# A change to a kernel

A Trainium2 kernel in raw Bass for eight cores. Each change is traced through the code before it is run; then its result is given, and at the end why.

## The inputs

From the reference program:

~~~python
D_MODEL = 1024
BATCH = 8
SEQ = 2048
DEPTH = 4
N_MIXERS = 3
N_A_LAYERS = (DEPTH + 2) // 3
N_B_LAYERS = (DEPTH + 1) // 3
N_C_LAYERS = DEPTH // 3
A_CHUNK = 128
A_GROUPS = 8
A_WIDTH = 3 * D_MODEL
A_GROUP_DIM = A_WIDTH // A_GROUPS
B_WIDTH = D_MODEL
B_WINDOWS = (2, 4, 8, 16)
B_GROUPS = len(B_WINDOWS)
B_GROUP_DIM = B_WIDTH // B_GROUPS
C_WIDTH = D_MODEL
C_KERNEL = 31
MLP_HIDDEN = 4 * D_MODEL
EPS = 1e-6
kernel_name = "interleaved_gmlp_pool_conformer_trunk"
def setup_inputs(seed: int = 0) -> dict:
    key = jax.random.key(seed)
    ks = iter(jax.random.split(key, 32))
    def nrm(shape, scale):
        return jax.random.normal(next(ks), shape, jnp.float32) * scale
    def gain(shape, noise=0.05):
        return 1.0 + nrm(shape, noise)
    na, nb, nc = N_A_LAYERS, N_B_LAYERS, N_C_LAYERS
    return {
        "x": nrm((BATCH, SEQ, D_MODEL), 1.0),
        "norm_mix": gain((DEPTH, D_MODEL)),
        "norm_mlp": gain((DEPTH, D_MODEL)),
        "norm_final": gain((D_MODEL,)),
        "a_w_in": nrm((na, D_MODEL, 2 * A_WIDTH), D_MODEL ** -0.5),
        "a_b_in": nrm((na, 2 * A_WIDTH), 0.01),
        "a_vn_g": gain((na, A_WIDTH)),
        "a_vn_b": nrm((na, A_WIDTH), 0.01),
        "a_w_s": nrm((na, A_GROUPS, A_CHUNK, A_CHUNK), A_CHUNK ** -0.5),
        "a_b_s": gain((na, A_GROUPS, A_CHUNK), 0.1),
        "a_w_out": nrm((na, A_WIDTH, D_MODEL), A_WIDTH ** -0.5),
        "b_w_in": nrm((nb, D_MODEL, B_WIDTH), D_MODEL ** -0.5),
        "b_w_grp": nrm((nb, B_GROUPS, B_GROUP_DIM, B_GROUP_DIM), B_GROUP_DIM ** -0.5),
        "b_b_grp": nrm((nb, B_GROUPS, B_GROUP_DIM), 0.01),
        "b_scale": gain((nb, B_WIDTH), 0.1),
        "b_w_out": nrm((nb, B_WIDTH, D_MODEL), B_WIDTH ** -0.5),
        "c_w_in": nrm((nc, D_MODEL, 2 * C_WIDTH), D_MODEL ** -0.5),
        "c_w_dw": nrm((nc, C_KERNEL, C_WIDTH), C_KERNEL ** -0.5),
        "c_b_dw": nrm((nc, C_WIDTH), 0.01),
        "c_ln_g": gain((nc, C_WIDTH)),
        "c_ln_b": nrm((nc, C_WIDTH), 0.01),
        "c_w_out": nrm((nc, C_WIDTH, D_MODEL), C_WIDTH ** -0.5),
        "m_w1": nrm((DEPTH, D_MODEL, MLP_HIDDEN), D_MODEL ** -0.5),
        "m_w2": nrm((DEPTH, MLP_HIDDEN, D_MODEL), MLP_HIDDEN ** -0.5),
    }
~~~

## The kernel

This version passes the check below. Parts that the changes do not touch are left out, as marked.

~~~python
import numpy as np
from contextlib import ExitStack
import concourse.bass as bass
import concourse.mybir as mybir
from concourse.bass_utils import run_bass_kernel_spmd
F32 = mybir.dt.float32
BF16 = mybir.dt.bfloat16
AF = mybir.ActivationFunctionType
ALU = mybir.AluOpType
D = 1024
KC = 8
AW = 3072
# ... lines 13 to 87 left out
class Marks:
# ... lines 89 to 96 left out
    def up(self, sem, *keys, by=1):
        n = self.count.get(sem, 0) + by
        self.count[sem] = n
        for key in keys:
            if self.silent and key in self.at:
                raise ValueError(f"marked twice: {key}")
            self.at[key] = (sem, n)
        return self.sems[sem], by
# ... lines 105 to 107 left out
class Engine:
# ... lines 109 to 112 left out
    def wait_ge(self, key):
        if key is None or self.marks.silent:
            return
        sem, n = self.marks.at[key]
        if self.seen.get(sem, 0) < n:
            self.seen[sem] = n
            self.e.wait_ge(self.marks.sems[sem], n)
class Ring:
# ... lines 121 to 124 left out
    def restart(self):
        self.order = list(range(self.n))
        self.held = [None] * self.n
    def take(self, use, among=None):
        slot = next(s for s in self.order if among is None or s in among)
        self.order.remove(slot)
        self.order.append(slot)
        old, self.held[slot] = self.held[slot], use
# ... lines 133 to 140 left out
def build_program():
# ... lines 142 to 164 left out
    sem_names = ["x_in%d" % i for i in range(10)] + ["pv_in", "consts", "invc", "banks", "stat_mm", "squares", "first_sq", "presum", "log", "inv_root",
                 "inv", "h", "mh", "relu", "hidden", "x_sum", "brow", "v_bias", "masked", "wmb", "gain_bias", "gelu_v", "v_stat",
                 "aggr", "v_root", "v_inv", "v_norm", "gelu_u", "gate", "gated", "bsp", "halo", "p", "sums", "pooled", "grp",
                 "sig", "glu", "yT", "clear", "spread", "spread_p", "toep0", "toep1", "conv", "conv2", "acc", "shifted", "mean_sq", "mean", "var", "cinv", "cent", "z", "scaled"]
# ... lines 169 to 173 left out
    up = mark.up
# ... lines 175 to 196 left out
    m_rstd = [m_rs01[:, 0, :], m_rs01[:, 1, :], m_rs23[:, 0, :], m_rs23[:, 1, :]]
    with ExitStack() as ph:
        a_S = sb("a_S", (128, ACJ, 128), F32, ph)
        a_v = sb("a_v", (128, 4, AW), BF16, ph)
        a_wmb = sb("a_wmb", (128, 8, 128), BF16, ph)
        a_brow = sb("a_brow", (128, AW), BF16, ph)
        a_uT = sb("a_uT", (128, ACJ, 512), BF16, ph)
        a_gt = [sb(f"a_gt{i}", (128, 512), F32, ph) for i in range(2)]
        a_stats = sb("a_stats", (128, 4, 6, 6), F32, ph)
        a_mv = sb("a_mv", (128, 4, 2), F32, ph)
        a_sdv = sb("a_sdv", (128, 4), F32, ph)
        a_nmr = sb("a_nmr", (128, 4), F32, ph)
    uTf = a_uT[:].rearrange("p a b -> p (a b)")
    def f32_view(lo):
        return uTf[:, lo * 512:(lo + 4) * 512].bitcast(F32).rearrange("p (g t) -> p g t", g=8)
    a_wst, a_wmf, a_bsb = f32_view(0), f32_view(4), f32_view(8)
    a_bvr = uTf[0:1, 12 * 512:18 * 512]
    with ExitStack() as ph:
        b_pext = [sb(f"b_pext{i}", (128, KC, 528), F32, ph) for i in range(2)]
        b_tA = sb("b_tA", (128, KC, 528), F32, ph)
        b_tB = sb("b_tB", (128, 6, 528), F32, ph)
        b_pooled = sb("b_pooled", (128, KC, 512), BF16, ph)
        b_bsp = sb("b_bsp", (128, 8), F32, ph)
        b_fx = sb("b_fx", (128, 2, 16), F32, ph)
    with ExitStack() as ph:
        c_reg = sb("c_reg", (128, 32768), BF16, ph)
        c_y = sb("c_y", (128, 2, 512), BF16, ph)
        c_sg = [sb(f"c_sg{i}", (128, 512), F32, ph) for i in range(2)]
        c_rs1 = sb("c_rs1", (128, 512), F32, ph)
    c_yT = [c_reg[:, 16384 + dc * 2048:16384 + (dc + 1) * 2048].rearrange("p (b c) -> p b c", c=32) for dc in range(KC)]
# ... lines 227 to 232 stand in the diff
    c_cT = [h[:].rearrange("p a b -> p (a b)").bitcast(F32) for h in hTp]
    last_sum = [None]
    first_sq = {}
    last_cm = {}
    bank_ring, w_ring, sq_ring, sd_ring = Ring(8), Ring(NSLOT), Ring(NSQ), Ring(2)
    def xs(kc, tt):
        return xT[:, kc, tt * 512:(tt + 1) * 512]
    def slot(r, use):
        return r.of.get(use, 0) if mark.silent else r.of[use]
    def bank(use):
        return banks[slot(bank_ring, use)]
# ... lines 244 to 249 stand in the diff
        return {0: ("s", l, 3, 23), 1: ("pooled", 3, 0), 2: ("cent", 1, 7)}[l % 3]
    def before(l, mlp):
        if mlp:
            return ("x", 7, 3, xv(l))
        return ("x", 7, 3, xv(l - 1, 3)) if l else None
    def pe_take(pe, use, among=None):
        i, old = bank_ring.take(use, among)
        if old is not None:
            pe.wait_ge(("drained", old))
        return banks[i]
    def pe_stat(pe, k):
        bk = pe_take(pe, ("stat", k))
        for kc in range(KC):
            pe.wait_ge(("sq", k, kc))
            keys = [("sq_taken", k, kc)] + ([("stat", k)] if kc == 7 else [])
            pe.e.matmul(bk[:], lhsT=onesm[:], rhs=sqb[slot(sq_ring, (k, kc))][:], start=(kc == 0), stop=(kc == 7)).then_inc(*up("stat_mm", *keys))
    def pe_stat_sum(pe, k):
        bk = pe_take(pe, ("stat", k))
        pe.wait_ge(("sum", k))
        pe.e.matmul(bk[:], lhsT=onesm[:], rhs=sqb[slot(sq_ring, (k, 7))][:], start=True, stop=True).then_inc(*up("stat_mm", ("sq_taken", k, 7), ("stat", k)))
    def pe_w1(pe, l, i, lo=0, hi=8):
        q, tt = UNITS[i]
        for fc in range(lo, hi):
            use = ("w1", l, 2 * q + fc // 4)
            bk = pe_take(pe, ("w1", l, i, fc))
            pe.wait_ge(("w", *use))
            pe.wait_ge(("mh", l, tt, 7))
            w = w_slot(use, 8)
            for kc in range(KC):
                mm = pe.e.matmul(bk[:], lhsT=w[:, kc, fc % 4 * 128:(fc % 4 + 1) * 128], rhs=h_all[tt][:, kc, :],
                                 start=(kc == 0), stop=(kc == 7))
            keys = [("w1", l, i, fc)] + ([("w_used", use)] if tt == 3 and fc % 4 == 3 else [])
            mm.then_inc(*up("banks", *keys))
    def pe_w2(pe, l, i):
        q, tt = UNITS[i]
        for dc in range(KC):
            if l == 3 and i == 15 and dc == 4:
                pe_stat(pe, ("f", 3, 2))
            bk = pe_take(pe, ("w2", l, i, dc))
            for fc in range(8):
# ... lines 290 to 292 left out
                mm = pe.e.matmul(bk[:], lhsT=w_slot(use, 4)[:, fc % 4, dc * 128:(dc + 1) * 128], rhs=m_aT[i % 2][:, fc, :],
                                 start=(fc == 0), stop=(fc == 7))
            keys = [("w2", l, i, dc)] + ([("w_used", ("w2", l, 2 * q + h)) for h in range(2)] if tt == 3 and dc == 7 else [])
# ... lines 296 to 310 left out
    def pe_mixer_a(pe, l):
        def bias_rows():
            for vp in range(6):
                bk = pe_take(pe, ("bv", l, vp))
                pe.wait_ge(("bvr", l))
                pe.e.matmul(bk[:], lhsT=onesm[0:1, :], rhs=a_bvr[:, vp * 512:(vp + 1) * 512], start=True, stop=True).then_inc(*up("banks", ("bv", l, vp)))
        def first_v():
            bks = [pe_take(pe, ("v", 0, 0, 0, c)) for c in range(4)]
            pe.wait_ge(("w", "wv", 0, 0, 0))
            w = w_slot(("wv", 0, 0, 0), 8)
            for kc in range(KC):
                pe.wait_ge(("h", 0, 0, kc))
                for c in range(4):
                    mm = pe.e.matmul(bks[c][:], lhsT=hTp[0][:, kc, c * 128:(c + 1) * 128], rhs=w[:, kc, :], start=(kc == 0), stop=(kc == 7))
                    if kc == 7:
                        mm.then_inc(*up("banks", ("v", 0, 0, 0, c), *([("w_used", ("wv", 0, 0, 0))] if c == 3 else [])))
        def v_part(tt):
            for vp in range(6):
                if tt == 0 and vp == 3:
                    for half in range(2):
                        bk = pe_take(pe, ("tr", l, half))
                        pe.wait_ge(("consts",))
                        pe.wait_ge(("wst", l))
                        for j in range(4):
                            tr = pe.e.transpose(out=bk[:, j * 128:(j + 1) * 128], in_=a_wst[:, half * 4 + j, :], identity=ident[:])
                        tr.then_inc(*up("banks", ("tr", l, half)))
                if tt == 0 and vp == 5:
                    for half in range(2):
                        bk = pe_take(pe, ("rs", l, half))
                        pe.wait_ge(("wmf", l, 1))
                        pe.e.matmul(bk[:], lhsT=onesf[:], rhs=a_wmf[:, half * 4:half * 4 + 4, :], start=True, stop=True).then_inc(
# ... lines 342 to 345 left out
                for c in range(4):
                    bk = pe_take(pe, ("v", l, tt, vp, c))
                    pe.wait_ge(("w", "wv", l, tt, vp))
                    pe.wait_ge(("h", l, tt, 7))
                    w = w_slot(("wv", l, tt, vp), 8)
                    for kc in range(KC):
                        mm = pe.e.matmul(bk[:], lhsT=hTp[tt % 2][:, kc, c * 128:(c + 1) * 128], rhs=w[:, kc, :], start=(kc == 0), stop=(kc == 7))
                    keys = [("v", l, tt, vp, c)] + ([("w_used", ("wv", l, tt, vp))] if c == 3 else [])
                    mm.then_inc(*up("banks", *keys))
        def u_group(tt, cj):
            bk = pe_take(pe, ("u", l, tt, cj))
            pe.wait_ge(("w", "wu", l, tt, cj // 4))
            pe.wait_ge(("h", l, tt, 7))
            w = w_slot(("wu", l, tt, cj // 4), 8)
            for kc in range(KC):
                mm = pe.e.matmul(bk[:], lhsT=w[:, kc, cj % 4 * 128:(cj % 4 + 1) * 128], rhs=hTp[tt % 2][:, kc, :], start=(kc == 0), stop=(kc == 7))
            keys = [("u", l, tt, cj)] + ([("w_used", ("wu", l, tt, cj // 4))] if cj % 4 == 3 else [])
            mm.then_inc(*up("banks", *keys))
        def s_group(tt, cj):
            bk = pe_take(pe, ("s", l, tt, cj))
            pe.wait_ge(("wmb", l))
            pe.wait_ge(("vn", l, tt, 3))
            for c in range(4):
                mm = pe.e.matmul(bk[:, c * 128:(c + 1) * 128], lhsT=a_v[:, c, cj * 128:(cj + 1) * 128], rhs=a_wmb[:, cj // 3, :], start=True, stop=True)
            mm.then_inc(*up("banks", ("s", l, tt, cj)))
        def o_part(tt):
            for dc in range(KC):
                bk = pe_take(pe, ("o", l, tt, dc))
                pe.wait_ge(("w", "wo", l, tt, dc // 2, 0))
                pe.wait_ge(("w", "wo", l, tt, dc // 2, 1))
                ws = [w_slot(("wo", l, tt, dc // 2, h), 16) for h in range(2)]
                for cj in range(ACJ):
                    pe.wait_ge(("gu", l, tt, cj))
                    mm = pe.e.matmul(bk[:], lhsT=ws[cj // 12][:, cj % 12, dc % 2 * 128:(dc % 2 + 1) * 128], rhs=a_uT[:, cj, :],
                                     start=(cj == 0), stop=(cj == 23))
                keys = [("o", l, tt, dc)] + ([("w_used", ("wo", l, tt, dc // 2, h)) for h in range(2)] if dc % 2 else [])
# ... lines 382 to 392 left out
        for tt in range(NT):
# ... lines 394 to 405 left out
    def pe_mixer_b(pe, l):
        def p_part(tt):
            for dc in range(KC):
                bk = pe_take(pe, ("p", tt, dc))
                pe.wait_ge(("w", "bi", tt, dc // 4))
                pe.wait_ge(("h", l, tt, 7))
                w = w_slot(("bi", tt, dc // 4), 8)
                for kc in range(KC):
                    mm = pe.e.matmul(bk[:], lhsT=w[:, kc, dc % 4 * 128:(dc % 4 + 1) * 128], rhs=hTp[tt % 2][:, kc, :], start=(kc == 0), stop=(kc == 7))
                keys = [("p", tt, dc)] + ([("w_used", ("bi", tt, dc // 4))] if dc % 4 == 3 else [])
# ... lines 416 to 420 left out
        def g_part(tt):
            wg = w_slot(("bg", tt), 16)
            for g in (3, 2, 1, 0):
                for ec in range(2):
                    bk = pe_take(pe, ("g", tt, g, ec))
                    pe.wait_ge(("w", "bg", tt))
                    pe.wait_ge(("pooled", tt, g))
                    for kk in range(2):
                        mm = pe.e.matmul(bk[:], lhsT=wg[:, g * 2 + kk, ec * 128:(ec + 1) * 128], rhs=b_pooled[:, 2 * g + kk, :], start=(kk == 0), stop=(kk == 1))
                    keys = [("g", tt, g, ec)] + ([("w_used", ("bg", tt))] if (g, ec) == (0, 1) else [])
                    mm.then_inc(*up("banks", *keys))
        def o_part(tt, h):
            for dc in range(4 * h, 4 * h + 4):
                bk = pe_take(pe, ("bo", tt, dc))
                pe.wait_ge(("w", "bo", tt, h))
                pe.wait_ge(("y2", tt, 0))
                w = w_slot(("bo", tt, h), 8)
                for kc in range(KC):
                    mm = pe.e.matmul(bk[:], lhsT=w[:, kc, dc % 4 * 128:(dc % 4 + 1) * 128], rhs=hTp[tt % 2][:, kc, :], start=(kc == 0), stop=(kc == 7))
                keys = [("bo", tt, dc)] + ([("w_used", ("bo", tt, h))] if dc % 4 == 3 else [])
                mm.then_inc(*up("banks", *keys))
        p_part(0)
        p_part(1)
        p_part(2)
        g_part(0)
        p_part(3)
        for tt in range(NT):
            o_part(tt, 0)
            if tt + 1 < NT:
                g_part(tt + 1)
            if tt == 2:
                pe_stat_sum(pe, ("m", l, 0))
            o_part(tt, 1)
# ... lines 454 to 465 stand in the diff
                    for kc in range(KC):
                        mm = pe.e.matmul(bk[:], lhsT=w[:, kc, dc % 4 * 128:(dc % 4 + 1) * 128], rhs=hTp[tt % 2][:, kc, :], start=(kc == 0), stop=(kc == 7))
                    mm.then_inc(*up("banks", (n, tt, dc)))
        def conv(dc):
            y = c_yT[dc]
            pe.wait_ge(("spread", dc, 1))
            pe.wait_ge(("spread", dc, 3))
            pe.wait_ge(("yT", 3, dc))
# ... lines 474 to 483 stand in the diff
                pe.wait_ge(("sq", (n, tt), dc))
                keys = [("sq_taken", (n, tt), dc)] + ([(n, tt)] if dc == 7 else [])
                pe.e.matmul(bk[:], lhsT=onesm[:], rhs=sqb[slot(sq_ring, ((n, tt), dc))][:], start=(dc == 0), stop=(dc == 7)).then_inc(
                    *up("stat_mm", *keys))
        def back01(tt):
            bm, bq = pe_take(pe, ("cm", tt + 2)), pe_take(pe, ("cq", tt + 2))
            bks = [pe_take(pe, ("co", tt, dc)) for dc in range(6)]
            for kc in range(KC):
                stat(bm, bq, tt + 2, kc)
                pe.wait_ge(("z", tt, kc))
                for dc in range(6):
                    pe.wait_ge(("w", "co", dc // 4))
                    w = w_slot(("co", dc // 4), 8)
                    mm = pe.e.matmul(bks[dc][:], lhsT=w[:, kc, dc % 4 * 128:(dc % 4 + 1) * 128], rhs=hTp[tt][:, kc, :], start=(kc == 0), stop=(kc == 7))
                    if kc == 7:
                        mm.then_inc(*up("banks", ("co", tt, dc)))
            back(tt, 6)
        def back(tt, first=0):
            for dc in range(first, KC):
                bk = pe_take(pe, ("co", tt, dc))
                pe.wait_ge(("z", tt, 7))
                w = w_slot(("co", dc // 4), 8)
                for kc in range(KC):
                    mm = pe.e.matmul(bk[:], lhsT=w[:, kc, dc % 4 * 128:(dc % 4 + 1) * 128], rhs=hTp[tt % 2][:, kc, :], start=(kc == 0), stop=(kc == 7))
                keys = [("co", tt, dc)] + ([("w_used", ("co", dc // 4))] if tt == 3 and dc % 4 == 3 else [])
                mm.then_inc(*up("banks", *keys))
# ... lines 510 to 523 stand in the diff
        pe_stat_sum(pe, ("m", l, 0))
        back(2)
        pe_w1(pe, l, 0, 4, 8)
        pe_stat_sum(pe, ("m", l, 1))
        back(3)
    def pe_program(e):
        pe = Engine(e, mark)
        pe.wait_ge(("consts",))
        for l in range(4):
            (pe_mixer_a, pe_mixer_b, pe_mixer_c)[l % 3](pe, l)
            pe_mlp(pe, l)
    def act_squares(act, k, tt, v):
        for kc in range(KC):
            i, old = sq_ring.take((k, kc))
            if old is not None:
                act.wait_ge(("sq_taken", *old))
            act.wait_ge(("x", kc, tt, v))
            act.e.activation(out=sqb[i][:], in_=xs(kc, tt), func=AF.Square).then_inc(*up("squares", ("sq", k, kc)))
    def act_inv(act, k, dst, free):
        act.wait_ge(("stat", k))
        act.wait_ge(free)
        act.e.activation(out=dst, in_=bank(("stat", k))[:], func=AF.Ln, bias=epst[:, 0:1], scale=1.0).then_inc(
            *up("log", ("log", k), ("drained", ("stat", k))))
        act.wait_ge(("log", k))
        act.e.activation(out=dst, in_=dst, func=AF.Exp, scale=-0.5).then_inc(*up("inv", ("inv", k)))
    def act_norm_inv(act, k):
        i, old = sd_ring.take(k)
        act_inv(act, k, sdb[i][:], ("sd_used", old) if old is not None else None)
    def act_norm(act, k, tt, v):
        act_squares(act, k, tt, v)
        act_norm_inv(act, k)
# ... lines 555 to 558 left out
    def act_w1(act, l, i, lo=0, hi=8):
        for fc in range(lo, hi):
# ... lines 561 to 585 left out
    def act_mixer_a(act, l):
        ia = l // 3
        bu = PCOLS[f"a_bu{ia}"]
        def v_part(tt):
            for vp in range(6):
# ... lines 591 to 593 left out
                for c in range(4):
                    act.wait_ge(("vb", l, tt, vp, c))
                    act.wait_ge(("s", l, tt - 1, 23) if tt else before(l, False))
# ... lines 597 to 626 left out
        for tt in range(NT):
# ... lines 628 to 643 left out
    def act_mixer_b(act, l):
        bs = PCOLS["b_scale"]
        def p_part(tt):
            for dc in range(KC):
                act.wait_ge(("p", tt, dc))
                act.wait_ge(("pooled", tt - 2, 0) if tt > 1 else before(l, False))
                act.wait_ge(("halo", tt - 1) if tt > 1 else None)
                act.e.activation(out=b_pext[tt % 2][:, dc, 16:528], in_=bank(("p", tt, dc))[:], func=AF.Copy).then_inc(
                    *up("p", ("pext", tt, dc), ("drained", ("p", tt, dc))))
                if (tt, dc) == (0, 5):
                    act_norm_inv(act, ("n", l, 2))
        def y_part(tt):
            for g in (3, 2, 1, 0):
                for ec in range(2):
                    oc = 2 * g + ec
                    act.wait_ge(("g", tt, g, ec))
                    act.wait_ge(("bsp",))
                    act.wait_ge(("bo", tt - 2, 7) if tt > 1 else ("p", tt + 2, 7))
                    keys = [("y2", tt, g)] if ec else []
                    act.e.activation(out=hTp[tt % 2][:, oc, :], in_=bank(("g", tt, g, ec))[:], func=AF.Identity, bias=b_bsp[:, oc:oc + 1],
                                     scale=pv[:, bs + oc:bs + oc + 1]).then_inc(*up("grp", ("drained", ("g", tt, g, ec)), *keys))
        p_part(0)
        act_squares(act, ("n", l, 3), 3, xv(l - 1, 3))
        p_part(1)
        act_norm_inv(act, ("n", l, 3))
        p_part(2)
        y_part(0)
        p_part(3)
        y_part(1)
        y_part(2)
        act_prep_squares(act, l, 0)
        y_part(3)
        act_prep_inv(act, l, 0)
        act_prep_squares(act, l, 1)
# ... lines 678 to 685 stand in the diff
                        act_squares(act, ("n", l, 3), 3, xv(l - 1, 3))
                act.wait_ge(("cg", tt, dc))
                act.wait_ge(("glu", tt, dc - 2) if dc > 1 else ("glu", tt - 1, dc + 6) if tt else before(l, False))
                act.e.activation(out=c_sg[dc % 2][:], in_=bank(("cg", tt, dc))[:], func=AF.Sigmoid).then_inc(
                    *up("sig", ("sig", tt, dc), ("drained", ("cg", tt, dc))))
# ... lines 691 to 698 stand in the diff
            for n, func in (("cm", AF.Identity), ("cq", AF.Square)):
                i, old = sq_ring.take(((n, tt), dc))
                if n == "cm" and dc == 7 and tt < 2:
                    last_cm[tt] = (i, old)
                    continue
                act.wait_ge(("sq_taken", *old))
                act.wait_ge(("acc_low" if tt < 2 else "acc", dc))
                act.e.activation(out=sqb[i][:], in_=c_acc(dc, tt), func=func, bias=pv[:, bd + dc:bd + dc + 1], scale=1.0).then_inc(
                    *up("squares", ("sq", (n, tt), dc)))
        def mean_square(tt):
            act.wait_ge(("cm", tt))
            act.wait_ge(("yT", 3, 7))
            act.e.activation(out=c_rs[tt], in_=bank(("cm", tt))[:], func=AF.Square).then_inc(*up("mean_sq", ("mean_sq", tt)))
        def moments(tt):
            act.wait_ge(("cm", tt))
            act.wait_ge(("cent", tt - 2, 7))
            act.e.activation(out=c_mean[tt % 2][:], in_=bank(("cm", tt))[:], func=AF.Copy).then_inc(*up("mean", ("drained", ("cm", tt))))
            act.wait_ge(("cq", tt))
            act.wait_ge(("nr", tt - 2, 7))
            act.e.activation(out=c_rs[tt % 2], in_=bank(("cq", tt))[:], func=AF.Copy).then_inc(*up("mean", ("mean", tt), ("drained", ("cq", tt))))
        def ln_inv(tt):
            act.wait_ge(("var", tt))
            act.e.activation(out=c_rs[tt % 2], in_=c_rs[tt % 2], func=AF.Ln, bias=epst[:, 0:1], scale=1.0).then_inc(*up("log", ("c_log", tt)))
            act.wait_ge(("c_log", tt))
            act.e.activation(out=c_rs[tt % 2], in_=c_rs[tt % 2], func=AF.Exp, scale=-0.5).then_inc(*up("cinv", ("cinv", tt)))
        def ln_chunk(tt, dc):
            act.wait_ge(("nr", tt, dc))
            act.wait_ge(("co", tt - 2, 7) if tt > 1 else ("acc", 7))
            act.e.activation(out=hTp[tt % 2][:, dc, :], in_=c_nr[dc % 2][:], func=AF.Silu, bias=pv[:, lb + dc:lb + dc + 1], scale=pv[:, lg + dc:lg + dc + 1]).then_inc(
                *up("z", ("z", tt, dc)))
# ... lines 729 to 740 stand in the diff
        mean_square(0)
        mean_square(1)
        ln_inv(0)
        ln_inv(1)
        for tt in range(2):
            for dc in range(KC):
                ln_chunk(tt, dc)
                stat(tt + 2, dc)
            moments(tt + 2)
        ln_inv(2)
        ln_inv(3)
        for dc in range(KC):
            ln_chunk(2, dc)
            if dc == 1:
                act_prep_squares(act, l, 0)
        act_prep_inv(act, l, 0)
        for dc in range(KC):
            ln_chunk(3, dc)
            if dc == 1:
                act_prep_squares(act, l, 1)
            if dc == 3:
                act_w1(act, l, 0, 0, 4)
        act_prep_inv(act, l, 1)
        act_w1(act, l, 0, 4, 8)
    def act_program(e):
        act = Engine(e, mark)
        act.wait_ge(("consts",))
        for l in range(4):
            (act_mixer_a, act_mixer_b, act_mixer_c)[l % 3](act, l)
            act_mlp(act, l)
# ... lines 771 to 786 left out
    def dve_after(dve, l, tt):
        if l < 3:
            dve_norm(dve, ("n", l + 1, tt), l + 1, tt, xv(l, 3), hTp[tt], ("w1", l, 14 + tt, 7))
# ... lines 790 to 797 left out
        keys = [("y", kc, tt)] + ([("sd_used", k)] if kc == 7 else [])
# ... lines 799 to 807 left out
    def dve_w1(dve, l, i, lo=0, hi=8):
        q, tt = UNITS[i]
        for fc in range(lo, hi):
            dve.wait_ge(("w1", l, i, fc))
            dve.wait_ge(("inv", ("m", l, tt)))
            dve.wait_ge(("aT", l, i, fc - 2) if fc > 1 else ("aT", l, i - 1, fc + 6) if i else mlp_free(l))
            dve.e.scalar_tensor_tensor(out=m_rl[fc % 2][:], in0=bank(("w1", l, i, fc))[:], scalar=0.0, in1=m_rstd[tt], op0=ALU.max, op1=ALU.mult).then_inc(
                *up("relu", ("rl", l, i, fc), ("drained", ("w1", l, i, fc))))
# ... lines 816 to 836 left out
    def dve_mixer_a(dve, l):
        ia = l // 3
        vg, vb = PCOLS[f"a_vng{ia}"], PCOLS[f"a_vnb{ia}"]
        def v_part(tt):
            for vp in range(6):
# ... lines 842 to 848 left out
                if tt == 0 and vp == 5:
                    dve.wait_ge(("bsb", l))
                    dve.wait_ge(("pv",))
                    for cj in range(ACJ):
                        g = cj // 3
                        dve.wait_ge(("rs", l, g // 4))
                        keys = {11: [("drained", ("rs", l, 0))], 23: [("drained", ("rs", l, 1)), ("S", l)]}.get(cj, [])
# ... lines 856 to 858 left out
                for c in range(4):
                    bk = bank(("v", l, tt, vp, c))
                    dve.wait_ge(("v", l, tt, vp, c))
                    dve.wait_ge(("brow", l, vp))
                    dve.e.tensor_tensor(out=bk[:], in0=bk[:], in1=a_brow[:, vp * 512:(vp + 1) * 512], op=ALU.add).then_inc(*up("v_bias", ("vb", l, tt, vp, c)))
# ... lines 864 to 903 left out
        for tt in range(NT):
# ... lines 905 to 919 left out
    def dve_mixer_b(dve, l):
# ... lines 921 to 945 left out
        def pool_group(tt, g):
            p, W, wn = b_pext[tt % 2], 528, B_WINDOWS[g]
            src = (b_tA[:, 0:2, :], b_tB[:, 0:2, :], b_tA[:, 4:6, :], b_tB[:, 4:6, :])[g]
            dve.wait_ge(("sum16", tt))
            dve.wait_ge(("g", tt - 1, 0, 1) if tt else None)
            dve.e.scalar_tensor_tensor(out=b_pooled[:, 2 * g:2 * g + 2, :], in0=src[:, :, 16:W], scalar=1.0 / wn, in1=p[:, 2 * g:2 * g + 2, 16:W],
                                       op0=ALU.mult, op1=ALU.subtract).then_inc(*up("pooled", ("pooled" if tt else "pooled_", tt, g)))
            if tt == 0:
# ... lines 954 to 956 left out
                dve.e.tensor_tensor(out=b_fx[:, :, 0:n], in0=src[:, :, 16:16 + n], in1=invc[:, 0:n].unsqueeze(1).broadcast_to([128, 2, n]), op=ALU.mult).then_inc(
                    *up("sums", ("fix", g)))
                dve.wait_ge(("fix", g))
                dve.wait_ge(("pooled_", 0, g))
                dve.e.tensor_tensor(out=b_pooled[:, 2 * g:2 * g + 2, 0:n], in0=b_fx[:, :, 0:n], in1=p[:, 2 * g:2 * g + 2, 16:16 + n], op=ALU.subtract).then_inc(
                    *up("pooled", ("pooled", 0, g), ("fixed", g)))
        dve.wait_ge(before(l, False))
        dve.e.tensor_tensor(out=b_bsp[:], in0=pv[:, bg:bg + 8], in1=pv[:, bs:bs + 8], op=ALU.mult).then_inc(*up("bsp", ("bsp",)))
        dve.e.memset(b_pext[0][:, :, 0:16], 0.0).then_inc(*up("halo", ("halo", 0)))
        dve_norm(dve, ("n", l, 2), l, 2, v0, hTp[0], ("p", 0, 7))
        for i in range(8):
            piece(0, i)
        dve_norm(dve, ("n", l, 3), l, 3, v0, hTp[1], ("p", 1, 7))
        for i in range(8):
            piece(1, i)
        for tt in range(NT):
            for i in range(8):
                if tt + 2 < NT:
                    piece(tt + 2, i)
                dve_add(dve, ("bo", tt, i), i, tt, xv(l))
            if tt in (1, 2):
                dve_prep(dve, l, tt - 1)
    def dve_mixer_c(dve, l):
        bd = PCOLS["c_bdw"]
        v0 = xv(l - 1, 3)
        def glu(tt, dc):
            dve.wait_ge(("ca", tt, dc))
            dve.wait_ge(("sig", tt, dc))
            dve.wait_ge(("yT", tt, dc - 2) if dc > 1 else ("yT", tt - 1, dc + 6) if tt else None)
            dve.e.tensor_tensor(out=c_y[:, dc % 2, :], in0=bank(("ca", tt, dc))[:], in1=c_sg[dc % 2][:], op=ALU.mult).then_inc(
                *up("glu", ("glu", tt, dc), ("drained", ("ca", tt, dc))))
# ... lines 988 to 1021 stand in the diff
            dve.e.tensor_tensor(out=c_rs[tt], in0=bank(("cq", tt))[:], in1=c_rs[tt], op=ALU.subtract).then_inc(*up("var", ("var", tt), ("drained", ("cq", tt))))
            dve.wait_ge(("sd_used", ("n", l, 3)))
            dve.e.tensor_copy(out=c_mean[tt][:], in_=bank(("cm", tt))[:]).then_inc(*up("var", ("mean", tt), ("drained", ("cm", tt))))
        def ln_head(tt):
            rs, tmp = c_rs[tt % 2], c_nr[0]
            dve.wait_ge(("mean", tt))
            dve.wait_ge(("z", 1, 7) if tt > 1 else None)
            dve.wait_ge(("var", tt - 1) if tt else None)
            dve.e.tensor_tensor(out=tmp[:], in0=c_mean[tt % 2][:], in1=c_mean[tt % 2][:], op=ALU.mult).then_inc(*up("var", ("mm", tt)))
            dve.wait_ge(("mm", tt))
            dve.e.tensor_tensor(out=rs, in0=rs, in1=tmp[:], op=ALU.subtract).then_inc(*up("var", ("var", tt)))
        def ln_chunk(tt, dc):
            nr = c_nr[dc % 2]
            dve.wait_ge(("acc", dc))
            dve.wait_ge(("mean", tt))
            dve.wait_ge(("var", tt | 1))
            dve.wait_ge(("z", tt, dc - 2) if dc > 1 else ("z", tt - 1, dc + 6) if tt else None)
            dve.e.scalar_tensor_tensor(out=nr[:], in0=c_acc(dc, tt), scalar=pv[:, bd + dc:bd + dc + 1], in1=c_mean[tt % 2][:],
                                       op0=ALU.add, op1=ALU.subtract).then_inc(*up("cent", ("cent", tt, dc)))
            dve.wait_ge(("cent", tt, dc))
            dve.wait_ge(("cinv", tt))
            dve.e.tensor_tensor(out=nr[:], in0=nr[:], in1=c_rs[tt % 2], op=ALU.mult).then_inc(*up("cent", ("nr", tt, dc)))
        def back(tt):
            for dc in range(KC):
                dve_add(dve, ("co", tt, dc), dc, tt, xv(l))
# ... lines 1047 to 1064 stand in the diff
                spread(dc + 2, 3)
        for tt in range(NT):
            if tt == 0:
                ln_head01(0)
                ln_head01(1)
            if tt == 2:
                ln_head(2)
                ln_head(3)
            for dc in range(KC):
                ln_chunk(tt, dc)
                if tt == 3 and dc == 3:
                    dve_w1(dve, l, 0, 0, 4)
                if tt and dc == (3 if tt == 3 else 1):
                    back(tt - 1)
            if tt == 1:
                dve_prep(dve, l, 0)
            if tt == 2:
                dve_prep(dve, l, 1)
        dve_w1(dve, l, 0, 4, 8)
        back(3)
    def dve_program(e):
        dve = Engine(e, mark)
        for l in range(4):
            (dve_mixer_a, dve_mixer_b, dve_mixer_c)[l % 3](dve, l)
            dve_mlp(dve, l)
    def load(pool, use, src):
        i, old = w_ring.take(use)
        if old is not None:
            pool.wait_ge(("w_used", old))
        pool.e.dma_start(out=ring[i][:, 0:src.shape[-1]], in_=src, max_dma_last_dim=8192).then_inc(*up("w_in%d" % i, ("w", *use), by=16))
    def sum_squares(pool, k):
        for kc in range(1, KC):
# ... lines 1097 to 1102 left out
            keys = [("sq_taken", k, kc), ("part", k, kc)] if kc < 7 else [("sum", k)]
# ... lines 1104 to 1107 left out
        last_sum[0] = ("sum", k)
    def pool_mlp(pool, l):
        for q in range(4):
            for h in range(2):
                load(pool, ("w1", l, 2 * q + h), dram["m_w1"][l, 2 * q + h])
# ... lines 1113 to 1127 left out
    def pool_mixer_a(pool, l):
# ... lines 1129 to 1137 left out
        if l == 3:
            pool.wait_ge(before(2, True))
        pool.e.dma_start(out=a_bvr, in_=dram["a_b_in"][ia:ia + 1, AW:2 * AW], max_dma_last_dim=8192).then_inc(*up("bv_in%d" % ia, ("bvr", l), by=16))
        v_part(0)
        for tt in range(NT):
# ... lines 1143 to 1163 left out
        def g_part(tt):
            load(pool, ("bg", tt), dram["b_w_grp"][0])
        p_part(0)
        p_part(1)
        p_part(2)
        g_part(0)
        p_part(3)
        for tt in range(NT):
            o_part(tt, 0)
            if tt == 3:
                sum_squares(pool, ("m", l, 0))
            if tt + 1 < NT:
                g_part(tt + 1)
            o_part(tt, 1)
    def pool_mixer_c(pool, l):
        for h in range(2):
            for n, o in (("ca", 0), ("cg", D)):
                load(pool, (n, h), dram["c_w_in"][0, o // 512 + h])
                if (n, h) != ("ca", 1):
                    sum_squares(pool, ("n", l, {("ca", 0): 0, ("cg", 0): 1, ("cg", 1): 2}[n, h]))
        i, old = w_ring.take(("toep", 0))
        pool.wait_ge(("w_used", old))
        for dc in range(KC):
            w_ring.of[("toep", dc)] = i
        def toep(dc):
            pool.wait_ge(("spread", dc - 2, 1) if dc > 1 else None)
            pool.wait_ge(("spread", dc - 2, 3) if dc > 1 else None)
            pool.e.dma_start(out=ring[i][:, dc % 2 * 2048:(dc % 2 + 1) * 2048], in_=dram["toep"][:, dc, :], max_dma_last_dim=8192).then_inc(
                *up("toep%d" % (dc % 2), ("toep", dc), by=16))
        def spread(dc, q):
# ... lines 1194 to 1206 stand in the diff
        for dc in range(KC):
            spread(dc, 0)
            spread(dc, 1)
            if dc + 2 < KC:
                toep(dc + 2)
        for h in range(2):
            load(pool, ("co", h), dram["c_w_out"][0, h])
    def pool_program(e):
        pool = Engine(e, mark)
        pool.e.memset(onesf[:], 1.0).then_inc(*up("consts", ("onesf",)))
        pool.e.memset(onesm[:], 1.0 / D).then_inc(*up("consts"))
        pool.e.memset(epst[:], EPS).then_inc(*up("consts"))
        pool.wait_ge(("onesf",))
        pool.e.affine_select(out=ident[:], in_=onesf[:], pattern=[[1, 128]], compare_op=ALU.is_equal, fill=0.0, base=0, channel_multiplier=-1).then_inc(
            *up("consts"))
        pool.e.affine_select(out=cmask[:], in_=onesf[:], pattern=[[1, 128]], compare_op=ALU.is_ge, fill=0.0, base=0, channel_multiplier=-1).then_inc(
            *up("consts", ("consts",)))
        for j in range(16):
            pool.e.memset(invc[:, j:j + 1], 1.0 / (j + 1)).then_inc(*up("invc", *([("invc",)] if j == 15 else [])))
        for l in range(4):
            (pool_mixer_a, pool_mixer_b, pool_mixer_c)[l % 3](pool, l)
            pool_mlp(pool, l)
    def sp_program(e):
        sp = Engine(e, mark)
        def load_x(tt, after):
            sp.wait_ge(after)
            n = 1 if tt else 2
            for h in range(2 * n):
                k = 4 // n
                sp.e.dma_start(out=xT[:, h * k:h * k + k, tt * 512:(tt + 1) * 512],
                               in_=dram["x"][h * k * 128:(h + 1) * k * 128, tt * 512:(tt + 1) * 512].rearrange("(kc p) s -> p kc s", p=128)).then_inc(
                    *up("x_in%d" % (tt * 2 + 2 + h if tt else h), *[("x", h * k + j, tt, 0) for j in range(k)], by=16))
        def spatial(l):
            ia = l // 3
            sp.wait_ge(before(2, True) if l else ("x", 7, 0, 0))
# ... lines 1242 to 1251 left out
        for tt in range(NT - 1):
# ... lines 1253 to 1259 left out
        for tt in range(NT):
# ... lines 1261 to 1294 left out
~~~

## The check

Each version is built for the chip and then run in the instruction-level simulator with its race detector on. The run must end, and the outputs must be finite and agree with the reference within bounds. A version can fail by a data race, a semaphore race, a deadlock, NaN or inf, wrong values, a read of memory that it has not written, or a refusal by the build. The simulator fills memory that was never written with NaN and refuses most reads of bytes that still belong to an earlier tile.

## Change 1, to the kernel above

~~~diff
--- before.py
+++ after.py
@@ -227,6 +227,7 @@
     c_regf = c_reg[:].bitcast(F32)
     c_low = c_regf[:, 0:8192].rearrange("p (t c s) -> p t c s", t=2, c=KC)
     c_up = c_regf[:, 8192:16384].rearrange("p (c t s) -> p c t s", c=KC, t=2)
+    c_tap = [c_reg[:, t * 8192 + 4096:t * 8192 + 8192].rearrange("p (a b) -> p a b", a=32) for t in range(2)]
     c_rs = [c_y[:].rearrange("p a b -> p (a b)").bitcast(F32), c_rs1[:]]
     c_mean = [sdb[0], sdb[1]]
     c_nr = c_sg
@@ -244,6 +245,14 @@
     def w_slot(use, a):
         s = ring[slot(w_ring, use)]
         return s[:].rearrange("p (a b) -> p a b", a=a)
+    def taps(n, dc):
+        return c_tap[n == "cg"] if dc in (0, 2) else w_slot((n, 1 - dc % 2), 32)
+    def taps_clear(n, dc):
+        return ("clear", n, 2 if dc in (0, 2) else 1 - dc % 2)
+    def cT(dc):
+        return c_cT[dc % 2 if dc > 4 else 0]
+    def cT_free(dc):
+        return {0: ("cg", 2, 7), 5: ("cg", 3, 7)}.get(dc, ("acc", dc - (2 if dc > 5 else 1)))
     def c_acc(dc, tt):
         return c_low[:, tt, dc, :] if tt < 2 else c_up[:, dc, tt - 2, :]
     def mlp_free(l):
@@ -454,12 +463,12 @@
         pe_stat_sum(pe, ("m", l, 1))
     LOW, HIGH = (0, 1, 2, 3), (4, 5, 6, 7)
     def pe_mixer_c(pe, l):
-        def glu(tt):
-            for dc in range(KC):
+        def glu(tt, lo=0, hi=KC, among=None):
+            for dc in range(lo, hi):
                 if tt < 2 and dc == 6:
                     pe_stat_sum(pe, ("n", l, tt + 2))
                 for n in ("ca", "cg"):
-                    bk = pe_take(pe, (n, tt, dc))
+                    bk = pe_take(pe, (n, tt, dc), among)
                     pe.wait_ge(("w", n, dc // 4))
                     pe.wait_ge(("h", l, tt, 7))
                     w = w_slot((n, dc // 4), 8)
@@ -474,10 +483,10 @@
             for j in range(4):
                 bk = pe_take(pe, ("cv", dc, j), LOW)
                 for c in range(8):
-                    w0, w1 = (w_slot((n, dc % 2), 32)[:, j * 8 + c, :] for n in ("ca", "cg"))
+                    w0, w1 = (taps(n, dc)[:, j * 8 + c, :] for n in ("ca", "cg"))
                     pe.e.matmul(bk[:, c * 64:(c + 1) * 64], lhsT=w0, rhs=y[:, :, j * 8 + c], start=True, stop=False)
                     mm = pe.e.matmul(bk[:, c * 64 + 1:(c + 1) * 64], lhsT=w1, rhs=y[:, 0:63, j * 8 + c], start=False, stop=True)
-                keys = [("w_used", (n, dc % 2)) for n in ("ca", "cg")] if j == 3 and dc > 5 else []
+                keys = [("w_used", (n, 1 - dc % 2)) for n in ("ca", "cg")] if j == 3 and dc > 5 else []
                 mm.then_inc(*up("banks", ("cv", dc, j), *keys))
         def stat(bm, bq, tt, dc):
             for bk, n in ((bm, "cm"), (bq, "cq")):
@@ -510,14 +519,17 @@
         glu(0)
         glu(1)
         glu(2)
-        glu(3)
-        held = [(pe_take(pe, ("cm", tt), HIGH), pe_take(pe, ("cq", tt), HIGH)) for tt in range(2)]
+        glu(3, 0, 4)
         for dc in range(KC + 2):
+            if dc < 4:
+                glu(3, 4 + dc, 5 + dc, HIGH)
             if dc < KC:
                 conv(dc)
-            if dc > 1:
+            if dc == 4:
+                held = [(pe_take(pe, ("cm", tt), HIGH), pe_take(pe, ("cq", tt), HIGH)) for tt in range(2)]
+            for done in {4: (0,), 5: (1, 2), 6: (3, 4)}.get(dc, (dc - 2,) if dc > 6 else ()):
                 for tt in range(2):
-                    stat(*held[tt], tt, dc - 2)
+                    stat(*held[tt], tt, done)
         back01(0)
         back01(1)
         pe_w1(pe, l, 0, 0, 4)
@@ -678,8 +690,8 @@
         act_prep_inv(act, l, 1)
     def act_mixer_c(act, l):
         bd, lg, lb = PCOLS["c_bdw"], PCOLS["c_lng"], PCOLS["c_lnb"]
-        def glu(tt):
-            for dc in range(KC):
+        def glu(tt, lo=0, hi=KC):
+            for dc in range(lo, hi):
                 if tt < 2 and dc == 7:
                     act_norm_inv(act, ("n", l, tt + 2))
                     if tt == 0:
@@ -691,8 +703,8 @@
         def evict(dc):
             for j in (0, 1):
                 act.wait_ge(("cv", dc, j))
-                act.wait_ge(("acc", dc - 2) if dc > 1 else ("cg", 2 + dc, 7))
-                act.e.activation(out=c_cT[dc % 2].rearrange("p (b c) -> p c b", c=32)[:, j * 8:(j + 1) * 8, :],
+                act.wait_ge(cT_free(dc))
+                act.e.activation(out=cT(dc).rearrange("p (b c) -> p c b", c=32)[:, j * 8:(j + 1) * 8, :],
                                  in_=bank(("cv", dc, j))[:].rearrange("p (c b) -> p c b", b=64), func=AF.Copy).then_inc(
                     *up("conv", ("cT", dc, j), ("drained", ("cv", dc, j))))
         def stat(tt, dc):
@@ -729,12 +741,14 @@
         glu(0)
         glu(1)
         glu(2)
-        glu(3)
+        glu(3, 0, 4)
         for dc in range(KC):
+            if dc < 4:
+                glu(3, 4 + dc, 5 + dc)
             evict(dc)
-            if dc > 0:
-                stat(0, dc - 1)
-                stat(1, dc - 1)
+            for done in {3: (0,), 4: (1, 2), 5: (3, 4)}.get(dc, (dc - 1,) if dc > 5 else ()):
+                stat(0, done)
+                stat(1, done)
         act.e.activation(out=warm[:], in_=epst[:], func=AF.Ln).then_inc(*up("log", ("warm",)))
         stat(0, 7)
         stat(1, 7)
@@ -988,34 +1002,36 @@
             dve.wait_ge(("glu", tt, dc))
             dve.e.transpose(out=c_yT[dc][:, tt * 16:(tt + 1) * 16, :].rearrange("p b c -> p (b c)"), in_=c_y[:, dc % 2, :]).then_inc(*up("yT", ("yT", tt, dc)))
         def clear(i):
-            dve.wait_ge(("cg", 3, 3 + 4 * i))
+            dve.wait_ge(("cg", 3, 3 + 4 * i) if i < 2 else before(l, False))
             for n in ("ca", "cg"):
-                dve.e.memset(w_slot((n, i), 32).rearrange("p a b -> p (a b)").bitcast(F32), 0.0).then_inc(*up("clear", ("clear", n, i)))
+                place = c_tap[n == "cg"] if i == 2 else w_slot((n, i), 32)
+                dve.e.memset(place.rearrange("p a b -> p (a b)").bitcast(F32), 0.0).then_inc(*up("clear", ("clear", n, i)))
         def spread(dc, q):
             lo, hi = 32 * q, 32 * q + 32
             for part, n in enumerate(("ca", "cg")):
                 dve.wait_ge(("toep", dc))
-                dve.wait_ge(("clear", n, dc % 2))
+                dve.wait_ge(taps_clear(n, dc))
                 dve.wait_ge(("cv", dc - 2, 3) if dc > 1 else None)
                 src = w_slot(("toep", dc), 4)[lo:hi, 2 * (dc % 2) + part, :].rearrange("p (c t) -> p c t", t=32)
                 keys = [("spread", dc, q)] if part else []
-                dve.e.tensor_copy(out=w_slot((n, dc % 2), 32)[lo:hi, :, lo:hi], in_=src).then_inc(*up("spread", *keys))
+                dve.e.tensor_copy(out=taps(n, dc)[lo:hi, :, lo:hi], in_=src).then_inc(*up("spread", *keys))
         def evict(dc):
             for j in (2, 3):
                 dve.wait_ge(("cv", dc, j))
-                dve.e.tensor_copy(out=c_cT[dc % 2].rearrange("p (b c) -> p c b", c=32)[:, j * 8:(j + 1) * 8, :],
+                dve.wait_ge(cT_free(dc))
+                dve.e.tensor_copy(out=cT(dc).rearrange("p (b c) -> p c b", c=32)[:, j * 8:(j + 1) * 8, :],
                                   in_=bank(("cv", dc, j))[:].rearrange("p (c b) -> p c b", b=64)).then_inc(
                     *up("conv2", ("cT", dc, j), ("drained", ("cv", dc, j))))
             dve.wait_ge(("cT", dc, 1))
             dve.wait_ge(("cT", dc, 3))
-            dve.e.transpose(out=c_low[:, :, dc, :], in_=c_cT[dc % 2][:, 0:1024]).then_inc(*up("acc", ("acc_low", dc)))
+            dve.e.transpose(out=c_low[:, :, dc, :], in_=cT(dc)[:, 0:1024]).then_inc(*up("acc", ("acc_low", dc)))
             if dc == 7:
                 dve.wait_ge(("acc_low", 7))
                 for tt in range(2):
                     dve.wait_ge(("sq_taken", *last_cm[tt][1]))
                     dve.e.tensor_scalar(out=sqb[last_cm[tt][0]][:], in0=c_acc(7, tt), scalar1=pv[:, bd + 7:bd + 8], scalar2=None, op0=ALU.add).then_inc(
                         *up("shifted", ("sq", ("cm", tt), 7)))
-            dve.e.transpose(out=c_up[:, dc, :, :].rearrange("p t s -> p (t s)"), in_=c_cT[dc % 2][:, 1024:2048]).then_inc(*up("acc", ("acc", dc)))
+            dve.e.transpose(out=c_up[:, dc, :, :].rearrange("p t s -> p (t s)"), in_=cT(dc)[:, 1024:2048]).then_inc(*up("acc", ("acc", dc)))
         def ln_head01(tt):
             dve.wait_ge(("cq", tt))
             dve.wait_ge(("mean_sq", tt))
@@ -1047,18 +1063,24 @@
         dve.wait_ge(before(l, False))
         for tt in range(NT):
             for dc in range(KC):
+                if (tt, dc) == (3, 4):
+                    break
                 glu(tt, dc)
-                if tt == 3 and dc == 4:
-                    clear(0)
-                if tt == 3 and dc == 6:
+                if (tt, dc) == (0, 1):
+                    clear(2)
+                if (tt, dc) == (2, 3):
                     spread(0, 2)
                     spread(0, 3)
             if tt < 2:
                 dve_norm(dve, ("n", l, tt + 2), l, tt + 2, v0, hTp[tt], ("cg", tt, 7))
-        clear(1)
-        spread(1, 2)
-        spread(1, 3)
         for dc in range(KC):
+            if dc < 4:
+                glu(3, 4 + dc)
+            if dc in (0, 3):
+                clear(dc // 3)
+            if dc == 0:
+                spread(1, 2)
+                spread(1, 3)
             evict(dc)
             if dc + 2 < KC:
                 spread(dc + 2, 2)
@@ -1194,13 +1216,14 @@
             lo, hi = 32 * q, 32 * q + 32
             for part, n in enumerate(("ca", "cg")):
                 pool.wait_ge(("toep", dc))
-                pool.wait_ge(("clear", n, dc % 2))
+                pool.wait_ge(taps_clear(n, dc))
+                pool.wait_ge(("sum", ("n", l, 3)))
                 pool.wait_ge(("cv", dc - 2, 3) if dc > 1 else None)
                 src = w_slot(("toep", dc), 4)[lo:hi, 2 * (dc % 2) + part, :].rearrange("p (c t) -> p c t", t=32)
                 keys = ([("spread", dc, q)] + ([("w_used", ("toep", 0))] if dc == 7 else [])) if part else []
                 if q == 0:
                     keys = keys[:1]
-                pool.e.tensor_copy(out=w_slot((n, dc % 2), 32)[lo:hi, :, lo:hi], in_=src).then_inc(*up("spread_p", *keys))
+                pool.e.tensor_copy(out=taps(n, dc)[lo:hi, :, lo:hi], in_=src).then_inc(*up("spread_p", *keys))
         toep(0)
         toep(1)
         sum_squares(pool, ("n", l, 3))
~~~

### Trace

1. Hunks in order.
 - Setup: `c_tap` is two views of `c_reg`, bf16 columns 4096..8191 and 12288..16383.
 - Helpers: `taps`, `taps_clear`, `cT`, `cT_free`.
 - PE `glu` gains `lo`, `hi`, `among`; `conv` reads `taps(n, dc)`; the `w_used` keys become `(n, 1 - dc % 2)`.
 - PE main loop: glu(3, 4..7) is interleaved with conv(0..3) on HIGH banks; `held` is taken at dc 4; the stats are delayed.
 - ACT: `glu` gains a range; `evict` uses `cT`/`cT_free`; the stats are delayed.
 - DVE: `clear(2)`, moved spreads, new waits in `evict`, a new loop.
 - Pool: `spread` uses `taps`/`taps_clear` and gains a wait on `("sum", ("n", l, 3))`.

2. Does `c_tap` overlap live bytes? `c_low` is f32 columns 0..8191 as (t, c, s), so t steps 8192 bf16 columns and c steps 1024. `c_tap[t]` is therefore `c_low[:, t, 4..7, :]`. The first write there as `c_low` is evict(4)'s first transpose. It follows waits on `("cT", 4, 1)` and `("cT", 4, 3)`, hence on cv(4). The last tap read is conv(2). The tensor engine page says matmuls start and complete in program order, so conv(2) is done by then. `c_yT` starts at column 16384, clear of both views. The overlap is harmless.

3. Who writes `c_tap` before conv(0) reads it? `clear(2)` memsets both views on DVE after glu(0,1), having waited on `before(l, False)`. The diagonal blocks come from spread(0, 0..1) on Pool and spread(0, 2..3) on DVE, each waiting on `("clear", n, 2)`. conv(0) waits on `("spread", 0, 1)` and `("spread", 0, 3)`. The 4096 bf16 columns view as 2048 f32, a legal memset in SBUF. Every byte is written first.

4. Which matrix goes where? dc 0 and 2 use `c_tap`. dc 1, 3, 5, 7 give 1 - 1 = 0, slots (ca,0) and (cg,0). dc 4 and 6 give 1 - 0 = 1, slots (ca,1) and (cg,1). The new `w_used` keys at dc 6 and 7 are (n,1) and (n,0), matching each slot's last reader. Slot 0's weights serve dc 0..3 of glu, and `clear(0)` waits on `("cg", 3, 3)`. Slot 1's serve dc 4..7, and `clear(1)` waits on `("cg", 3, 7)`. The map is consistent.

5. `cT`: dc 0..4 use `c_cT[0]` (hTp[0]), 5 and 7 use `c_cT[1]`, 6 uses `c_cT[0]`. Free keys: dc 0 waits on cg(2,7), the last reader of hTp[0]; dc 5 waits on cg(3,7), the last of hTp[1]; dc 1..4 wait on acc(dc-1); dc 6 on acc(4); dc 7 on acc(5). Each is the previous owner of that buffer. ACT and DVE both wait on it before writing. No overwrite here.

6. PE banks. conv stays in LOW. glu(3, 4..7) takes two HIGH banks per trip. Trips 0 and 1 reuse banks of earlier glu chunks; trips 2 and 3 reuse those of glu(3,4) and glu(3,5). Their drains come from ACT's sigmoid and DVE's multiply, which both engines issue before the corresponding evict. `held` at dc 4 needs glu(3,6) and glu(3,7) drained, which DVE issues in its trips 2 and 3. Banks alone make no cycle, provided DVE reaches those trips.

7. DVE order against its own waits. The `clear` semaphore is raised only by `clear`, twice per call, and mixer C runs once (l = 2). By trace order: `clear(2)` gives 1, 2; `clear(0)` gives 3, 4; `clear(1)` gives 5, 6. Now run the loop:
 - dc 0: glu(3,4); `if dc in (0, 3): clear(dc // 3)` gives clear(0); spread(1, 2) and spread(1, 3) need clear 0 (count 3, then 4), just issued on DVE; cg(3,3) is behind PE already. evict(0) needs cv(0,2..3). Then spread(2, 2..3), which need clear 2, toep(2) and cv(0,3). toep(2) follows Pool's spread(0,1) and DVE's spread(0,3), the latter issued at (2,3). This trip completes.
 - dc 1: glu(3,5), evict(1), spread(3, 2..3), which need clear 0, toep(3) and cv(1,3). This completes.
 - dc 2: glu(3,6), no clear, evict(2), then `if dc + 2 < KC:` calls spread(4, 2).

8. What does spread(4, 2) wait on? `dve.wait_ge(taps_clear(n, dc))` with dc = 4: 4 is not in (0, 2), so the key is `("clear", n, 1 - 4 % 2)` = `("clear", n, 1)`. For "ca" that is clear ≥ 5. Counts 5 and 6 come only from `clear(1)`, at `dc in (0, 3)` with dc = 3, the next trip of this same DVE stream. Does anything skip the wait? `Engine.wait_ge` returns early only for a None key or in the silent pass. In the real pass `self.seen` for `clear` on DVE is at most 4, from waits on clear 2 and clear 0, so the wait is emitted. The silent pass has recorded the key, so no lookup error stops it earlier.

9. So DVE stands at clear ≥ 5 with its own increment behind it. Could another engine supply it? Pool only waits on that key, in its own spread(4, 0); PE and ACT never raise `clear`. PE issues conv(2) and glu(3,7), conv(3) at most, then waits in conv(4) on `("spread", 4, 1)` and `("spread", 4, 3)`. Pool holds at spread(4, 0) for the same clear. ACT waits on acc(2) for its evict(3): evict(2) has already issued that, so it can pass and then stalls later. The stall is permanent. In the old text `clear(1)` stood before the loop and dc 4 used slot 0, cleared earlier still. The new slot swap makes dc 4 the first user of slot 1 while moving its clear to trip 3.

10. Remaining places. Pool's new `("sum", ("n", l, 3))` wait is on its own earlier instruction and blocks nothing. The ACT stats delayed to trips 3..5 wait on `acc_low` of 0..4, always from an earlier trip's evict on DVE; PE's matching stats come after `held`. The delayed order is the same on both sides (0; 1, 2; 3, 4; 5; ...). No race shows up before trip 2 in the lines printed; the bodies of `sum_squares` and of `dve_norm` are left out and not judged.

11. Weighing. The tap placement, the reuse of hTp and the bank split each close. The fault met first is the DVE wait on `("clear", "ca", 1)` in spread(4, 2), one loop trip ahead of its only producer on the same in-order queue. It holds on every schedule. The forecast is a deadlock in mixer C, with DVE, Pool and PE all held at dc 4.

Verdict before the run: it deadlocks (chance of passing: 2 in 100).

### Result

The version deadlocked.

~~~text
DeadlockException: Deadlock detected!
simulate(): machine quiescent with 5 timeline(s) still parked — deadlock:
  Core 0: DVE waits for an instruction of its own.
  Core 0: DVE is stuck at I-7749 (EventSemaphore, just before kernel.py:1017): clear (Sem149) is 4 and must be >= 5. DVE I-7762 (Memset, kernel.py:1008) would add 1, but comes 13 instructions after this wait, on the same engine; 1 more instruction would add to it.
  Core 0: ACT is stuck at I-3060 (EventSemaphore, just before kernel.py:707): banks (Sem113) is 1018 and must be >= 1019. PE I-20517 (Matmult, kernel.py:488) would add 1, but comes 19 instructions after I-20498, where PE is stuck; 889 more instructions would add to it.
  Core 0: SP is stuck at I-63 (EventSemaphore, just before kernel.py:1265): x_sum (Sem125) is 320 and must be >= 352. DVE I-7882 (TensorTensor, kernel.py:799) would add 1, but comes 133 instructions after I-7749, where DVE is stuck; 319 more instructions would add to it.
  Core 0: PL is stuck at I-837 (EventSemaphore, just before kernel.py:1226): clear (Sem149) is 4 and must be >= 5. DVE I-7762 (Memset, kernel.py:1008) would add 1, but comes 13 instructions after I-7749, where DVE is stuck; 1 more instruction would add to it.
  Core 0: PE is stuck at I-20498 (EventSemaphore, just after kernel.py:488): spread_p (Sem151) is 16 and must be >= 20. PL I-839 (TensorCopy, kernel.py:1226) would add 1, but comes 2 instructions after I-837, where PL is stuck; 15 more instructions would add to it.
~~~

## Trying a fix

Steps 7 to 9 found this fault. The message confirms it: DVE is stuck at clear (Sem149) 4, needing 5, in `spread(4, 2)`, and its own Memset, 13 instructions later, belongs to `clear(1)` in trip 3. Pool waits for that count; PE needs Pool's spread_p of 20.

~~~diff
--- before.py
+++ after.py
@@ -1077,10 +1077,11 @@
             if dc < 4:
                 glu(3, 4 + dc)
-            if dc in (0, 3):
-                clear(dc // 3)
             if dc == 0:
+                clear(0)
                 spread(1, 2)
                 spread(1, 3)
             evict(dc)
+            if dc == 2:
+                clear(1)
             if dc + 2 < KC:
                 spread(dc + 2, 2)
~~~

`clear(1)` now precedes `spread(4, 2)`. Its wait for `("cg", 3, 7)` needs only PE's step after conv(2), whose HIGH banks hold chunk 5, drained in trip 1, so no cycle forms. Both weight slots have had their last read by then, and the order of `clear` counts stays the same. The remaining risk is a hidden fault in the delayed stats or in left-out lines; the printed waits for taps, hTp and banks close. Chance of passing: 88 in 100.

The patched version passed the check.

The run confirms that `clear(1)` after `evict(2)` lets mixer C finish and that no second fault shows; it does not test the new hunks one by one, and the patched version was not run on a chip. The patch cures the fault and keeps the prefetch of dc 4 two trips ahead. It gives up only the clear's place in trip 3: DVE waits for `("cg", 3, 7)` before `glu(3, 7)`.

## Why change 1 failed

The rule is that a wait placed in an engine's stream before the only instruction that can satisfy it never ends. It comes from the code and the message; the Trainium skill's page on TensorE makes the VectorE queue strictly in order, so a chip would hang too (not run).

Before the change, `clear(1)` stood ahead of the whole loop, and dc 4 used slot 0, cleared at (3, 4), so every prefetch found its clear already issued.

The trace in hindsight. The forecast was right, and by the real cause. Steps 7 to 9 decided it and hold: the count order, the key for dc = 4, and the missing outside producer. The failing run settles that nothing before trip 2 of the DVE loop stops it. It does not test steps 2, 5 and 6 beyond that point, though the patched version passes with those lines unchanged. Step 10 left `sum_squares` and `dve_norm` unjudged, as their bodies are left out. The trace named no second fault, and none showed.

To carry over. When a change remaps which buffer each loop trip uses, or moves the clears of those buffers, list for each engine, trip by trip, the wait on a clear against the place in the same stream where that clear is issued, counting prefetch calls such as `dc + 2`.
